# A change to a kernel

A Trainium2 kernel in raw Bass. Each change is traced through the code before it is run; then its result is given, and at the end why.

## The inputs

From the reference program:

~~~python
D_MODEL = 1024
BATCH = 1
SEQ = 512
DEPTH = 1
PLE_DIM = 256
D_MIX = D_MODEL
W_GRP = D_MIX // 4
N_HEADS_GRP = 4
HEAD_DIM = W_GRP // N_HEADS_GRP
GMLP_CHUNK = 128
RGLRU_CONV = 4
RGLRU_C = 8.0
HGRN_CHUNK = 64
POOL_WINDOWS = (2, 4, 8, 16)
D_FF = 2816
FFN_CONV = 3
EPS = 1e-6
COLS_A = 2 * W_GRP
COLS_B = 2 * W_GRP
COLS_C = 4 * W_GRP
COLS_D = W_GRP
OFF_B = COLS_A
OFF_C = OFF_B + COLS_B
OFF_D = OFF_C + COLS_C
D_PROJ = OFF_D + COLS_D
DEPTH_2 = 2
HEAD_DIM_2 = 64
ATTN_Q_HEADS = 8
ATTN_KV_HEADS = 2
ATTN_GROUP = ATTN_Q_HEADS // ATTN_KV_HEADS
ATTN_WIDTH = ATTN_Q_HEADS * HEAD_DIM_2
ATTN_KV_WIDTH = ATTN_KV_HEADS * HEAD_DIM_2
WINDOW = 128
ATTN_BLOCK = 128
RWKV_HEADS = 8
RWKV_WIDTH = RWKV_HEADS * HEAD_DIM_2
DECAY_LORA = 64
ICLR_LORA = 64
GATE_LORA = 128
RWKV_SIZES = (RWKV_WIDTH, RWKV_WIDTH, RWKV_WIDTH, DECAY_LORA, ICLR_LORA, GATE_LORA)
RWKV_COLS = sum(RWKV_SIZES)
RWKV_LN_EPS = 64e-5
RET_HEADS = 8
RET_WIDTH = RET_HEADS * HEAD_DIM_2
RET_CHUNK = 128
def setup_inputs(seed=0):
    out = dict(first_inputs(seed))
    for name, value in second_inputs(seed + 1).items():
        if name != "x":
            out[name + "_2"] = value
    return out
def setup_inputs(seed=0):
    import zlib
    import numpy as np
    out = dict(_drawn_inputs(seed))
    spreads = {}
    factors = {'a_ln_g': 8.0,
     'a_ln_b': 7.787,
     'b_ba': 8.0,
     'b_bx': 8.0,
     'c_norm_g': 5.286,
     'norm2_g': 2.71,
     'norm3_g': 26.327,
     'attn_q_norm_g_2': 8.0,
     'attn_k_norm_g_2': 8.0,
     'attn_sinks_2': 147.906,
     'rwkv_w2_2': 8.0,
     'rwkv_a0_2': 3.614,
     'rwkv_k_k_2': 7.183,
     'rwkv_k_a_2': 5.912,
     'rwkv_lnx_g_2': 6.065,
     'rwkv_lnx_b_2': 5.984,
     'norm2_g_2': 2.706}
    for name, (base, spread) in spreads.items():
        noise = np.random.default_rng([zlib.crc32(name.encode()), seed]).standard_normal(out[name].shape)
        drawn = base * np.exp(spread * noise) if base else spread * noise
        out[name] = jnp.asarray(drawn.astype(out[name].dtype))
    for name, factor in factors.items():
        out[name] = (out[name] * factor).astype(out[name].dtype)
    return out
~~~

## The kernel

This version passes the check below. Parts that the changes do not touch are left out, as marked.

~~~python
from contextlib import ExitStack
import numpy as np
import concourse.bass as bass
from concourse import mybir
F32, F32R, U32 = mybir.dt.float32, mybir.dt.float32r, mybir.dt.uint32
ACT, ALU = mybir.ActivationFunctionType, mybir.AluOpType
AX = mybir.AxisListType
P = 128
T = 512
NT = T // P
D = 1024
DC = D // P
# ... lines 13 to 20 left out
B1_IN, X_OUT, O_PAIRS, PE_PAIRS = 9, 4, 24, 8
FFN_PAIRS = sum(PARTS) + X_OUT * len(PARTS)
B1_PAIRS = B1_IN + 2 * X_OUT + FFN_PAIRS + PE_PAIRS
# ... lines 24 to 58 left out
    lev = [(i[:, None] // (2 * m) == i[None, :] // (2 * m)) & (i[:, None] % (2 * m) < m) & (i[None, :] % (2 * m) >= m)
           for m in (1, 2, 4, 8, 16, 32, 64)]
# ... lines 61 to 80 left out
def build(nc, dram, out):
    ctx = ExitStack()
    with ctx:
# ... lines 84 to 108 left out
        m1 = {}
        for name, shape in (("ta", (2, T)), ("tb", (2, T)), ("tc", (2, T)), ("td", (2, T + 16)), ("te", (2, T)), ("tf", (2, T)),
# ... lines 111 to 115 left out
        att, _ = place("att", (2, 2, 4, P))
# ... lines 117 to 194 left out
        xg_ready, hid_ready = sem("xg_ready"), sem("hid_ready")
        y_ready, x_in, squared = sem("y_ready"), [sem(f"x_in{c}") for c in range(DC)], sem("squared")
# ... lines 197 to 230 left out
        def _(sp):
# ... lines 232 to 254 left out
            load(B1_IN - 2, ("w1_in", "w1_in"), I + 2, from_pair=2); I += B1_IN
# ... lines 256 to 268 left out
                    load(n, (name, name), I, l); I = I + n
                sp.wait_ge(s2["done"], l * NT + NT)
                sp.sem_inc(pe_turn, 1)
                for name, _ in RETAT:
                    sp.dma_start(K[name][:], dram[name]).then_inc(retat_in, 16)
                load(O_PAIRS, ("w2_gate", "w2_o"), I, l); I = I + O_PAIRS
                load(X_OUT, ("w2_out", "w2_out"), I, l); I = I + X_OUT
                for k, n in enumerate(PARTS):
                    load(n, (f"w2_up{k}",) * 2, I, l); I = I + n
                    load(X_OUT, (f"w2_down{k}",) * 2, I, l); I = I + X_OUT
            for c in range(DC):
                sp.wait_ge(x_final, DC * (LAYERS - 1) + c + 1)
                sp.dma_start(out[c], x[:, c, :]).then_inc(stored, 16)
            sp.wait_ge(stored, 16 * DC)
        @block.gpsimd
        def _(pool):
            for s in range(2):
                pool.sem_inc(w_split[s], 1)
            def high_part(s, I, n):
                pool.wait_ge(raw_in[s], 16 * (I + 1))
                pool.wait_ge(hi_done[s], I + 1)
                pool.sem_inc(pool_turn, 1)
                nc.gpsimd.tensor_scalar(w_hi[:, s, 0:n], raw[:, s, 0:n], 1.0, 0.0, ALU.mult, ALU.add).then_inc(w_half[s], 1)
            def low_part(s, I, n):
                pool.wait_ge(slot_done[s], I + 1)
                pool.sem_inc(pool_turn, 1)
                pool.drain()
                nc.gpsimd.tensor_tensor(w_lo[:, s, 0:n], raw[:, s, 0:n], bits(w_hi[:, s, 0:n]),
                                        ALU.subtract).then_inc(w_split[s], 1)
            def split_pair(widths, I):
                for s in range(2):
                    high_part(s, I, widths[s] * P)
                    low_part(s, I, widths[s] * P)
            def split(pairs, widths, I0):
                with pool.Fori(0, pairs) as i:
                    split_pair(widths, I0 + i)
            def ffn_split(I):
                for n in PARTS:
# ... lines 307 to 313 stand in the diff
                lj = m1["td"][:, j, 0:T].rearrange("p (n t) -> p n t", n=NT)
# ... lines 315 to 320 stand in the diff
            pool.sem_inc(s1["kh"], 1)
# ... lines 322 to 328 stand in the diff
            for b in (A, B):
                nc.gpsimd.memset(b[:, :, 0:16], 0.0)
            def kept(dst, src):
                nc.gpsimd.tensor_scalar(dst, src, 1.0, 0.0, ALU.mult, ALU.add)
            def double(dst, src, w, rows, j):
                tt(dst[rows, j, 16:16 + T], src[rows, j, 16:16 + T], src[rows, j, 16 - w:16 - w + T], ALU.add)
            top, low, both = slice(0, HD), slice(HD, P), slice(0, P)
            kept(A[:, :, 16:], z[:, 12:14, :])
            pool.drain()
            double(B, A, 1, both, 0)
            pool.drain()
            double(B, A, 1, both, 1)
            split_pair((4, 4), B1_IN + 1)
            pool.drain()
            kept(A[top, 0, 16:], B[top, 0, 16:])
            pool.drain()
            double(A, B, 2, low, 0)
            pool.drain()
            double(A, B, 2, both, 1)
            pool.drain()
            double(B, A, 4, both, 1)
            split_pair((4, 4), B1_IN + 2)
            pool.drain()
# ... lines 352 to 364 stand in the diff
            with pool.Fori(0, LAYERS) as l:
                I = B1_PAIRS + l * LAYER_PAIRS
                split(RW_PAIRS + 1, (DC, DC), I); I = I + RW_PAIRS
                tl = rw["SCB"][:].rearrange("p h n s t -> p (h n) s t")[:, :, 0, :]
                for j in range(4):
                    high_part(0, I + 2 * j + 1, DC * P)
                    for lev in range(1, 6):
                        if lev == 3:
                            low_part(0, I + 2 * j + 1, DC * P)
                        elif lev == 4:
                            high_part(1, I + 2 * j + 1, DC * P)
                        elif lev == 5:
                            low_part(1, I + 2 * j + 1, DC * P)
                        if lev == 1:
                            pool.wait_ge(s2["scev"], l * 16 + 4 * j + 2)
                        elif lev > 2:
                            pool.wait_ge(s2["y"], l * 40 + 10 * j + 2 * (lev - 2))
                        pool.sem_inc(pool_turn, 1)
                        nc.gpsimd.tensor_tensor(rw["TL"][:, lev % 2].rearrange("p h n t -> p (h n) t"), tl,
                                                K["lev"][:, lev:lev + 1, :].to_broadcast([P, 8, CH]), ALU.mult)
                        pool.drain()
                        pool.sem_inc(s2["tl"], 1)
                    pool.wait_ge(s2["st"], l * 28 + 7 * j + 1)
                    pool.sem_inc(pool_turn, 1)
                    nc.gpsimd.tensor_tensor(x[:, 2 * j:2 * j + 2, :], x[:, 2 * j:2 * j + 2, :],
                                            z_rt[:, 15:16, :].to_broadcast([P, 2, T]), ALU.mult)
                    pool.drain()
                    pool.sem_inc(s2["tl"], 1)
                    split_pair((DC, DC), I + 2 * j + 2)
                split(RET_PAIRS - 2 * NT + AT_PAIRS - 1, (DC, DC), I + 2 * NT + 1); I = I + RET_PAIRS + AT_PAIRS
                split(O_PAIRS, (DC, 4), I); I = I + O_PAIRS
                split(X_OUT, (DC, DC), I); I = I + X_OUT
                ffn_split(I)
        @block.tensor
        def _(pe):
            for s in range(2):
                pe.sem_inc(slot_done[s], 1)
                pe.sem_inc(hi_done[s], 1)
            def mm(o, a, b, first, last, shared=False):
                return nc.tensor.matmul(o, a, b, start=first, stop=last, skip_group_check=shared)
            def slot(s, I, a, chunks, early=False, stat=None):
                hi, lo = a
                if early:
                    pe.wait_ge(w_half[s], I + 1)
                else:
                    pe.wait_ge(w_split[s], I + 2)
                pe.wait_ge(acc_free[s], I + 1)
                pe.sem_inc(pe_turn, 1)
                n = len(chunks)
                for m, v in ((0, hi), (0, lo), (1, hi)):
                    w = (w_hi, w_lo)[m]
                    if early and m == 1:
                        pe.wait_ge(w_split[s], I + 2)
                        pe.sem_inc(pe_turn, 1)
                    for k, c in enumerate(chunks):
                        last = mm(acc[s][:], w[:, s, k * P:(k + 1) * P], v[:, c, :], v is hi and m == 0 and k == 0, m == 1 and k == n - 1)
                    if v is lo:
                        last.then_inc(hi_done[s], 1)
                        if stat is not None:
                            pe.wait_ge(keep_in, load_wait * len(keep_names))
                            stats(stat)
                last.then_inc(slot_done[s], 1)
# ... lines 427 to 458 left out
            def normed(pairs, I, count, stat):
                late(0, I, xg, full, xg_ready, count, early=True)
                stats(stat)
                slot(1, I, xg, full)
                slots(pairs - 1, I + 1, xg, full)
# ... lines 464 to 468 left out
            def hid_slots(I, n, count, ahead=0):
                if not ahead:
                    late(0, I, hid, range(n), hid_ready, count)
                    slot(1, I, hid, range(n))
# ... lines 473 to 491 left out
            def slots(pairs, I0, a, chunks):
                with pe.Fori(0, pairs) as i:
                    for s in range(2):
                        slot(s, I0 + i, a, chunks)
            xg, hid, yy, em = (xg_hi, xg_lo), (hid_hi, hid_lo), (y_hi, y_lo), (emb_hi, emb_lo)
            y1, y2, four = (y1_hi, y1_lo), (y2_hi, y2_lo), range(4)
            full = range(DC)
            def stats(count):
                pe.wait_ge(sumsq_ready, count)
                pe.sem_inc(pe_turn, 1)
                mm(bank[5][:], K["ones"][:], sumsq[:], True, True).then_inc(stat_ready, 1)
            def feed_forward(I, hid0, xg0, stat, ahead=0):
                for k, n in enumerate(PARTS):
                    if k == 0:
                        normed(n, I, xg0, stat)
                    else:
                        slots(n, I, xg, full)
                    I = I + n
                    hid_slots(I, n, hid0 + sum(PARTS[:k]), ahead and ahead - n); I = I + X_OUT
                return I
            def head_sums(o, v):
                return mm(o, K["headones"][:], v, True, True)
            pe.wait_ge(zero_in, 1)
            for _ in range(3):
                mm(bank[5][:], z[:, 17, 0:P], z[:, 17, :], True, True)
            late(0, 0, xg, full, xg_ready, 0)
            slot(1, 0, xg, full, stat=1)
            def pair(i):
                for s in range(2):
                    slot(s, i, xg, full)
            def transposed(b, src):
                for n in range(NT):
                    for c in range(2):
                        last = nc.tensor.transpose(bank[b + n // 2][:, (2 * (n % 2) + c) * P:(2 * (n % 2) + c + 1) * P],
                                                   src[:, c, n * P:(n + 1) * P], K["ident"][:])
                last.then_inc(s1["vT"], 1)
            pair(1)
            pair(2)
            pe.wait_ge(first_in, load_wait * len(FIRST))
            pe.wait_ge(s1["conv"], 1)
            for k, name in enumerate(("wa", "wx")):
                for j in range(2):
                    last = mm(bank[2 + 2 * k + j][:], K[name][:, j, :], m1["ta"][:, j, :], True, True)
            last.then_inc(s1["ri"], 1)
            pair(3)
            slot(0, 4, xg, full)
            pe.wait_ge(s1["z"], 4)
# ... lines 539 to 544 stand in the diff
            for j in range(2):
                for n in range(NT):
                    for p in range(2):
                        h = 2 * j + p
# ... lines 549 to 555 stand in the diff
            for lev in range(8):
                pe.wait_ge(s1["qk"], lev + 1)
                for half in range(2):
                    if count >= 10:
                        pe.wait_ge(s1["sca"], count - 9)
                    elif count >= 2:
                        pe.wait_ge(s1["scev"], count - 1)
                    elif count == 0:
                        pe.wait_ge(s1["gel"], 1)
                    for tile in range(2):
                        for j in range(2):
                            for p in range(2):
                                sl = slice((2 * half + tile) * P, (2 * half + tile + 1) * P)
                                r = slice(p * HD, (p + 1) * HD)
                                kk, qq = (m1[("tc", "th")[lev % 2]], m1[("tb", "tg")[lev % 2]]) if lev < 7 else (m1["te"], z[:, 6:8, :])
                                last = mm(bank[2 * (count % 2) + p][:, (2 * tile + j) * P:(2 * tile + j + 1) * P],
                                          kk[r, j, sl], qq[r, j, sl], True, True)
                    last.then_inc(s1["sc"], 1)
                    count += 1
                if lev == 0:
                    pe.wait_ge(s1["z"], 7)
                    pe.wait_ge(s1["sig"], 1)
                    transposed(4, m1["th"])
                if lev < 3:
                    slot((lev + 1) % 2, 7 + (lev + 1) // 2, xg, full)
                if lev == KH_LEV:
                    pe.wait_ge(s1["kh"], 1)
                    pe.wait_ge(s1["iev"], 1)
                    for n in range(NT - 1):
                        for j in range(2):
                            o = bank[4 + n // 2][:, (2 * (n % 2) + j) * P:(2 * (n % 2) + j + 1) * P]
                            last = nc.tensor.transpose(o, z[:, 8 + j, n * P:(n + 1) * P], K["ident"][:])
                    last.then_inc(s1["khT"], 1)
                if lev == KV_LEV:
                    pe.wait_ge(s1["khv"], 1)
                    for n in range(NT - 1):
                        for j in range(2):
                            last = mm(bank[4 + n // 2][:, (2 * (n % 2) + j) * P:(2 * (n % 2) + j + 1) * P], states(n)[:, j * P:(j + 1) * P],
                                      itok[:, n, j * P:(j + 1) * P], True, True)
                    last.then_inc(s1["kv"], 1)
                if 3 <= lev < 7:
                    if lev == 3:
                        pe.wait_ge(y_ready, 4)
                    for s in range(2 if lev < 6 else 1):
                        slot(s, B1_IN + lev - 3, yy, four)
# ... lines 601 to 607 left out
            for j in range(2):
                for n in range(NT):
                    for p in range(2):
                        h = 2 * j + p
                        last = mm(bank[4 + j][p * HD:(p + 1) * HD, n * P:(n + 1) * P], itok[:, n, h * HD:(h + 1) * HD],
                                  att[:, n // 2, p, 2 * (n % 2) + j, :], False, True, True)
# ... lines 614 to 621 left out
            slot(1, B1_IN + 3, yy, four)
            rest = range(4, DC)
            late(0, B1_IN + X_OUT, yy, rest, y_ready, 4, (2, 3, 0, 1))
            slot(1, B1_IN + X_OUT, yy, rest)
            slots(X_OUT - 1, B1_IN + X_OUT + 1, yy, rest)
            I = feed_forward(B1_IN + 2 * X_OUT, 0, DC, 2, 10)
            late(0, I, xg, full, xg_ready, 2 * DC)
            stats(3)
            slot(1, I, em, range(2))
            with pe.Fori(1, PE_PAIRS) as i:
                slot(0, I + i, xg, full, early=True)
                slot(1, I + i, em, range(2), early=True)
            stats(4)
            with pe.Fori(0, LAYERS) as l:
# ... lines 636 to 679 left out
                def rwkv_pair(j):
# ... lines 681 to 723 left out
                    for lev in range(1, 6):
# ... lines 725 to 742 left out
                        elif lev == 3 and j < 3:
# ... lines 744 to 790 left out
                    for i in range(1, 2 * NT):
# ... lines 792 to 801 left out
                        elif i < 2 * NT - 1 and passes < 96:
# ... lines 803 to 805 left out
                late(0, I, xg, full, xg_ready, DC * (2 * l + 3))
                stats(2 * l + 5)
                slot(1, I, xg, full)
                with pe.Fori(1, 3) as i:
                    for s in range(2):
                        slot(s, I + i, xg, full)
# ... lines 812 to 816 left out
                with pe.Fori(3, RW_PAIRS - 1) as i:
                    for s in range(2):
                        slot(s, I + i, xg, full)
                slot(0, I + RW_PAIRS - 1, xg, full)
                for k in range(3, -1, -1):
                    sums(0, k)
                slot(1, I + RW_PAIRS - 1, xg, full)
# ... lines 824 to 840 left out
                slot(0, I, xg, full)
                slot(1, I, xg, full)
                variance(3)
                slot(0, I + 1, xg, full)
                slot(1, I + 1, xg, full)
                query_sums(0)
                slot(0, I + 2, xg, full)
                after("done", 3, 1, 1)
                query_sums(1)
                slot(1, I + 2, xg, full)
# ... lines 851 to 882 left out
                for n in range(NT):
# ... lines 884 to 889 left out
                    else:
                        slot(0, F, xg, full)
# ... lines 892 to 902 left out
                    slot(1, F, y1, four)
# ... lines 904 to 918 left out
                    slot(0, F + 1, xg, full)
# ... lines 920 to 927 left out
                    slot(1, F + 1, y1, four)
                I = O + 2 * NT
                for n in range(NT):
                    F = I + 2 * n
                    slot(0, F, xg, full)
# ... lines 933 to 935 left out
                    slot(1, F, y2, four)
                    slot(0, F + 1, xg, full)
# ... lines 938 to 944 left out
                    slot(1, F + 1, y2, four)
# ... lines 946 to 958 left out
                slot(0, I, xg, full)
                pe.wait_ge(s4["done"], l * NT + NT)
                pe.sem_inc(pe_turn, 1)
                slot(1, I, y1, four)
                with pe.Fori(1, DC) as j:
                    slot(0, I + j, xg, full)
                    slot(1, I + j, y1, four)
# ... lines 966 to 970 left out
        def _(dve):
# ... lines 972 to 989 left out
            def add_to_x(I0, rounds=None, final=False):
                def low_half(j):
                    dve.wait_ge(hi_ready, rounds + j + 1)
                    tt(sumsq[:], sumsq[:], bank[2 + j % 2][:], ALU.add)
                    tt(xg_lo[:, j, :], bank[j % 2][:], bits(xg_hi[:, j, :]), ALU.subtract).then_inc(xg_ready, 1)
# ... lines 995 to 998 left out
                    tt(x[:, j, :], x[:, j, :], acc[j % 2][:], ALU.add).then_inc(acc_free[j % 2], 1)
                    dve.drain()
                    if final:
                        dve.sem_inc(x_final, 1)
                    if rounds is not None:
                        dve.sem_inc(x_ready, 1)
                        if j > 0:
                            low_half(j - 1)
                if rounds is not None:
                    dve.drain()
                    low_half(DC - 1)
            def scaled(s, I, dst):
                done(s, I)
                return tt(dst, acc[s][:], rstd[:])
            def hidden(j, gate, val, h=None):
                h = ffn["h"][:] if h is None else h
                tt(h, gate, val)
                dve.drain()
                splitted(hid_hi[:, j, :], hid_lo[:, j, :], h).then_inc(hid_ready, 1)
            def swiglu(I, pre0, rounds):
                for k, n in enumerate(PARTS):
                    with dve.Fori(0, n) as i:
                        scaled(0, I + i, ffn["t"][:]).then_inc(acc_free[0], 1)
                        dve.drain()
                        dve.sem_inc(h_pre, 1)
                        scaled(1, I + i, ffn["sq"][:]).then_inc(acc_free[1], 1)
                        dve.drain()
                        dve.wait_ge(h_act, pre0 + i + 1)
                        hidden(i, ffn["act"][:], ffn["sq"][:])
                    I, pre0 = I + n, pre0 + n
                    dve.drain()
                    last = k == len(PARTS) - 1
                    add_to_x(I, rounds if last else None, last); I = I + X_OUT
                return I
            def ms(ap, val=0.0):
                return v.memset(ap, val)
            dve.sem_inc(s3["rev"], 1)
            ms(z[:, 17, :])
# ... lines 1037 to 1042 stand in the diff
                dve.wait_ge(square_in, c + 1)
                tt(sumsq[:], sumsq[:], bank[c % 5][:], ALU.add)
                dve.drain()
                dve.sem_inc(squared, 1)
            for c in range(DC):
                dve.wait_ge(hi_ready, c + 1)
                v.scalar_tensor_tensor(xg_lo[:, c, :], x[:, c, :], K["gains"][:, G_N1, c:c + 1], bits(xg_hi[:, c, :]),
                                       ALU.mult, ALU.subtract).then_inc(xg_ready, 1)
                if c % 2:
                    squares_in(c // 2)
# ... lines 1053 to 1060 stand in the diff
                if s == 1:
                    dve.drain()
                    dve.sem_inc(s1["z"], 1)
            for s in range(2):
                take(0, s, z[:, 2:4, :])
            vtok = z[:, 14:16, :].rearrange("p (s t) c -> p s (t c)", s=1)[:, 0, :].rearrange("p (n c) -> p n c", n=NT)
            itok = z[:, 16:18, :].rearrange("p (s t) c -> p s (t c)", s=1)[:, 0, :].rearrange("p (n c) -> p n c", n=NT)
            vec = K["vec1"]
            def col(k):
                return vec[:, k:k + 1]
            for j in range(2):
                v.tensor_copy(m1["td"][:, j, 16:], z[:, 2 + j, :])
            dve.drain()
            for j in range(2):
                v.tensor_scalar(m1["ta"][:, j, :], m1["td"][:, j, 16:16 + T], col(U_CW + 4 * j + 3), col(U_CB + j), ALU.mult, ALU.add)
            dve.drain()
            for k in range(3):
                for j in range(2):
                    v.scalar_tensor_tensor(m1["ta"][:, j, :], m1["td"][:, j, 13 + k:13 + k + T], col(U_CW + 4 * j + k),
                                           m1["ta"][:, j, :], ALU.mult, ALU.add)
                dve.drain()
                if k == 0:
                    take(1, 0, z[:, 4:6, :])
            dve.sem_inc(s1["conv"], 1)
            lam, lp = vec[:, U_LAM:U_LAM + 2], [sml[:, 8 + 2 * k:10 + 2 * k] for k in range(8)]
            v.tensor_scalar(lp[0], lam, -1.0, 0.0, ALU.mult, ALU.max)
            v.tensor_scalar(lp[1], lam, -1.0, None, ALU.mult)
            dve.drain()
            tt(lp[1], lp[1], lam, ALU.min)
            dve.drain()
            dve.sem_inc(s1["la"], 1)
            take(1, 1, z[:, 4:6, :])
            tt(K["ws"][:], K["ws"][:], mid(K["causal"][:], 4)).then_inc(s1["wm"], 1)
            zf = z[:, 8:10, :]
            take(2, 0, zf)
            dve.wait_ge(s1["ea"], 1)
            v.tensor_scalar(lp[3], lp[2], 2.0, None, ALU.add)
            dve.drain()
# ... lines 1099 to 1103 left out
            ms(lp[5], 1.0 / 19)
# ... lines 1105 to 1115 left out
            take(2, 1, zf)
# ... lines 1117 to 1122 left out
            take(3, 0, m1["tg"])
            dve.wait_ge(s1["sil"], 1)
            v.scalar_tensor_tensor(m1["th"][:], zf, 0.0, m1["tf"][:], ALU.min, ALU.subtract)
            take(3, 1, m1["tg"])
            lf = m1["td"][:, :, 0:T]
# ... lines 1128 to 1131 left out
            def decays(lev):
                m, e = 1 << lev, m1[("tf", "ta")[lev % 2]]
                for j in range(2):
                    lj = lf[:, j, :].rearrange("p (b m) -> p b m", m=2 * m)
                    tt(e[:, j, :].rearrange("p (b m) -> p b m", m=2 * m), lj, lj[:, :, m - 1:m].to_broadcast([P, T // (2 * m), 2 * m]), ALU.subtract)
                dve.drain()
                dve.sem_inc(s1["ex"], 1)
# ... lines 1139 to 1146 left out
            def chosen(lev):
                for half in range(2):
                    dve.wait_ge(s1["sc"], 2 * lev + half + 1)
                    for p in range(2):
                        v.copy_predicated(att[:, half, p], mid(K["hgmask"][:, lev, :], 4), r3(bank[2 * half + p][:], 4))
                    dve.drain()
                    dve.sem_inc(s1["scev"], 1)
            def added(tiles):
                if 0 in tiles:
                    dve.wait_ge(s1["kv"], 1)
                    ms(z[:, 8:10, :])
# ... lines 1158 to 1167 left out
                                                       ALU.mult, ALU.add)
                    dve.drain()
                    dve.sem_inc(s1["st"], 1)
            def partial(i, both=range(2)):
                for s in both:
                    done(s, B1_IN + i)
                    tt(x[:, 2 * i + s, :], x[:, 2 * i + s, :], acc[s][:], ALU.add).then_inc(acc_free[s], 1)
            decays(0)
            take(4, 0, z[:, 0:2, :])
            dve.wait_ge(s1["scan"], 1)
            tt(m1["tb"][:], m1["tb"][:], z[:, 16:18, :])
            dve.drain()
            dve.sem_inc(s1["hx"], 1)
            dve.wait_ge(s1["act1"], 2)
            st = sml[:, 24:48].rearrange("p (n c) -> p n c", n=NT)
            ag = sml[:, 48:56].rearrange("p (n c) -> p n c", n=NT)
            for n in range(NT):
                v.bn_stats(st[:, n, :], vtok[:, n, :])
            dve.drain()
            for n in range(NT):
                v.bn_aggr(ag[:, n, :], st[:, n, :])
            dve.drain()
            dve.sem_inc(s1["lv"], 1)
            take(4, 1, z[:, 0:2, :])
            dve.wait_ge(s1["sqr"], 1)
            for n in range(NT):
                v.tensor_scalar(vtok[:, n, :], vtok[:, n, :], ag[:, n, 0:1], sml[:, n:n + 1], ALU.subtract, ALU.mult)
            dve.drain()
            tt(vtok, vtok, mid(K["lng"][:], NT))
            dve.drain()
            tt(vtok, vtok, mid(K["lnb"][:], NT), ALU.add)
            dve.drain()
            dve.sem_inc(s1["vn"], 1)
            take(5, 0, z[:, 6:8, :])
            dve.wait_ge(s1["rh"], 1)
            tt(m1["ta"][:], m1["ta"][:], m1["tb"][:])
            dve.drain()
# ... lines 1205 to 1212 stand in the diff
            dve.wait_ge(s1["sv"], 1)
            for j in range(2):
                tt(r3(m1["tg"][:, j, :], NT), r3(bank[j][:], NT), mid(K["bs"][:, j, :], NT), ALU.add)
            dve.drain()
            dve.sem_inc(s1["gel"], 1)
            tt(z[:, 0:2, :], m1["tg"][:], z[:, 0:2, :])
            dve.drain()
            dve.wait_ge(s1["qs"], 1)
            for lev in range(7):
                dve.wait_ge(s1["hl"], lev + 1)
                if lev == 1:
# ... lines 1224 to 1250 stand in the diff
            dve.wait_ge(s1["dwy"], 1)
            for j in range(2):
                v.tensor_scalar(m1["tg"][:, j, :], bank[2 + j][:], col(U_DS + j), None, ALU.mult)
# ... lines 1254 to 1265 stand in the diff
            norm_end(2)
            I, pre = B1_IN + 2 * X_OUT, 0
            fw = vec[:, U_FW:U_FW + 6 * FFC].rearrange("p (i s k) -> p i s k", s=2, k=3)
            fb = vec[:, U_FB:U_FB + 2 * FFC].rearrange("p (i s) -> p i s", s=2)
            for k, n in enumerate(PARTS):
                if k == 1:
                    dve.wait_ge(first_in, load_wait * (len(FIRST) + 1))
                    for j in range(2):
                        splitted(emb_hi[:, j, :], emb_lo[:, j, :], emb[:, j, :])
                with dve.Fori(0, n) as i:
                    c = i + sum(PARTS[:k])
                    for s in range(2):
                        pad, cv = ffn["pad"][:, s, :], bank[s][:]
                        if s == 0:
                            dve.wait_ge(h_act, pre + i) if k else None
                        scaled(s, I + i, pad[:, 2:]).then_inc(acc_free[s], 1)
                        dve.drain()
                        v.tensor_scalar(cv, pad[:, 2:], fw[:, bass.ds(c, 1), s, 2], fb[:, bass.ds(c, 1), s], ALU.mult, ALU.add)
                        for d in range(2):
                            dve.drain()
                            v.scalar_tensor_tensor(cv, pad[:, d:d + T], fw[:, bass.ds(c, 1), s, d], cv, ALU.mult, ALU.add)
                        dve.drain()
                        if s == 0:
                            dve.sem_inc(h_pre, 1)
                    dve.wait_ge(h_act, pre + i + 1)
                    hidden(i, ffn["act"][:], bank[1][:], bank[2][:])
                    dve.drain()
                I, pre = I + n, pre + n
                dve.drain()
                add_to_x(I, 2 * DC if k == len(PARTS) - 1 else None); I = I + X_OUT
            norm_end(3)
            ms(sumsq[:])
            ms(sumsq_fin)
            dve.drain()
            def embedding_gate(j):
                scaled(0, I + j, ffn["t"][:]).then_inc(acc_free[0], 1)
                dve.drain()
# ... lines 1303 to 1315 left out
            def low_half(c, count):
                dve.wait_ge(hi_ready, 3 * DC + count)
                v.scalar_tensor_tensor(xg_lo[:, c, :], x[:, c, :], K["gains"][:, G_L, c:c + 1], bits(xg_hi[:, c, :]),
                                       ALU.mult, ALU.subtract).then_inc(xg_ready, 1)
# ... lines 1320 to 1341 left out
            with dve.Fori(0, LAYERS) as l:
# ... lines 1343 to 1366 left out
                def decays(j, step):
                    zr, zk = z_rw[:, j, :], z_rw[:, 4 + j, :]
                    if step == 1:
                        after("sig", j, 1, 1)
                        dve.sem_inc(dve_turn, 1)
                        v.tensor_tensor_scan(Lr, K["reset64"][:], eM, 0.0, ALU.mult, ALU.add)
                        dve.drain()
                    elif step == 2:
                        tt(eM, Lr, eM, ALU.subtract)
                        v.tensor_scalar(rw["end"][:], in_chunks(Lr)[:, :, CH - 1], -DECAY, None, ALU.mult)
                        say("L")
                    elif step == 4:
                        after("sig", j, 1, 1)
                        dve.sem_inc(dve_turn, 1)
                        v.tensor_scalar(kp, ra, -1.0, pcol(V_KA + j, 1), ALU.add, ALU.mult)
                        dve.drain()
                    elif step == 5:
                        v.scalar_tensor_tensor(kp, kp, 1.0, zk, ALU.add, ALU.mult)
                        dve.drain()
                    elif step == 6:
                        v.scalar_tensor_tensor(bon, zr, pcol(V_RK + j, 1), kp, ALU.mult, ALU.mult)
                        say("nrm_in")
# ... lines 1389 to 1423 left out
                def rwkv_pair(j):
                    F = I + 2 * j
                    def take(s, k):
                        scaled(s, F + k, z_rt[:, 4 * j + 2 * k + s, :]).then_inc(acc_free[s], 1)
# ... lines 1428 to 1455 left out
                    take(0, 0)
                    for lev in range(1, 6):
# ... lines 1458 to 1464 left out
                        elif lev == 2:
                            take(1, 0)
                        elif lev == 4 and j > 0:
                            low(j - 1)
                        elif lev == 5:
                            take(0, 1)
                            if j < 3:
                                decays(j + 1, 1)
# ... lines 1473 to 1480 left out
                        elif lev == 3 and j > 0:
                            high(j - 1)
                        elif lev == 4 and j < 3:
                            decays(j + 1, 4)
# ... lines 1485 to 1487 left out
                    if j < 3:
                        for step in (2, 5, 6):
                            decays(j + 1, step)
                    after("dd", j, 1, 7)
                    v.tensor_copy(rw["S"][:, 1, :], bank[2][:, 0:HD])
# ... lines 1493 to 1502 left out
                        v.scalar_tensor_tensor(rw["S"][:, i + 1, :], rw["S"][:, i, :], rw["pc"][:, n, c:c + 1],
                                               bank[2 + c][:, n * HD:(n + 1) * HD], ALU.mult, ALU.add)
# ... lines 1505 to 1509 left out
                    take(1, 1)
                rw_order = (12, 13, 0, 4, 8, 1, 5, 9, 2, 6, 10, 3, 7, 11)
                for i in range(RW_PAIRS):
# ... lines 1513 to 1521 left out
                    if i == 3:
                        for step in range(1, 3):
                            decays(0, step)
                    if i == 4:
                        for step in range(4, 7):
                            decays(0, step)
# ... lines 1528 to 1562 left out
                ms(rt["R"][:])
# ... lines 1564 to 1684 left out
                ms(rstd_fin, 1.0)
# ... lines 1686 to 1688 left out
        def _(act):
# ... lines 1690 to 1765 left out
            act.wait_ge(s1["mlt"], 1)
            fn(m1["tc"][:], z[:, 2:4, :], ACT.Exp, scale=-1.0)
            fn(m1["tb"][:], z[:, 2:4, :], ACT.Tanh)
            table(LOG_EXP)
            act.drain()
            inv = z[:, 16:18, :]
            fn(inv, m1["tb"][:], ACT.Ln, bias=1.0)
            act.drain()
            fn(inv, inv, ACT.Exp, scale=-1.0).then_inc(s1["scan"], 1)
            def decay(lev):
                act.wait_ge(s1["ex"], lev + 1)
                e = m1[("tf", "ta")[lev % 2]]
                fn(e[:], e[:], ACT.Abs)
                act.drain()
                fn(e[:], e[:], ACT.Exp, scale=-1.0).then_inc(s1["hl"], 1)
            decay(0)
            table(GELU)
            act.wait_ge(s1["vT"], 1)
            for b in range(2):
                last = fn(z[:, 14 + b, :], bank[b][:], ACT.Gelu_apprx_tanh)
            last.then_inc(s1["act1"], 1)
            table(LOG_EXP)
            act.wait_ge(s1["lv"], 1)
            ag = sml[:, 48:56].rearrange("p (n c) -> p n c", n=NT)
            rsqrt(sml[:, 0:4], ag[:, :, 1], 1, 0).then_inc(s1["sqr"], 1)
            table(SQRT)
            act.wait_ge(s1["hx"], 1)
            fn(m1["tb"][:], m1["tb"][:], ACT.Sqrt, scale=2.0).then_inc(s1["rh"], 1)
            table(GELU)
            act.wait_ge(s1["z"], 5)
            fn(z[:, 0:2, :], z[:, 0:2, :], ACT.Gelu_apprx_tanh).then_inc(s1["act1"], 1)
            table(SILU)
            act.wait_ge(s1["z"], 6)
            fn(z[:, 6:8, :], z[:, 6:8, :], ACT.Silu).then_inc(s1["qs"], 1)
            table(LOG_EXP)
            decay(1)
            decay(2)
            act.wait_ge(s1["vT"], 2)
# ... lines 1804 to 1817 stand in the diff
                low = [sml[:, at + k * j:at + k * (j + 1)] for j in range(2)]
                mids = [m1["td"][:, j, 0:T].rearrange("p (b m) -> p b m", m=2 * m)[:, :, m - 1] for j in range(2)]
                for j in range(2):
                    fn(low[j], mids[j], ACT.Copy, scale=-1.0)
                act.drain()
                act.wait_ge(s1["qk"], lev - 1)
                e = m1[("tf", "ta")[lev % 2]]
                for j in range(2):
                    for b in range(k):
                        t0 = 2 * m * b
                        fn(e[:, j, t0:t0 + m], m1["td"][:, j, t0:t0 + m], ACT.Exp, scale=-1.0, bias=m1["td"][:, j, t0 + m - 1:t0 + m])
                        last = fn(e[:, j, t0 + m:t0 + 2 * m], m1["td"][:, j, t0 + m:t0 + 2 * m], ACT.Exp, bias=low[j][:, b:b + 1])
                last.then_inc(s1["hl"], 1)
            def corners_of(lev):
                m = 1 << lev
                for half in range(2):
                    act.wait_ge(s1["sc"], 2 * lev + half + 1)
                    for p in range(2):
                        for r in range(0, P, 2 * m):
                            last = fn(att[r:r + m, half, p, :, r + m:r + 2 * m], r3(bank[2 * half + p][r:r + m, :], 4)[:, :, r + m:r + 2 * m], ACT.Copy)
                    last.then_inc(s1["sca"], 1)
            act.wait_ge(s1["scev"], 8)
            corners_of(4)
            act.wait_ge(s1["khT"], 1)
            for n in range(NT - 1):
                last = fn(states(n), bank[4 + n // 2][:, (n % 2) * 2 * P:(n % 2 + 1) * 2 * P], ACT.Copy)
            last.then_inc(s1["khv"], 1)
            corners_of(5)
            table(SILU)
            act.wait_ge(s1["z"], 8)
            fn(z[:, 10:12, :], z[:, 10:12, :], ACT.Silu)
            corners_of(6)
            table(LOG_EXP)
            for j in range(2):
                act.wait_ge(s1["os"], j + 1)
                fn(m1["ta"][:, j, :], bank[4 + j][:], ACT.Square).then_inc(s1["osq"], 1)
            for j in range(2):
# ... lines 1855 to 1886 left out
            with act.Fori(0, LAYERS) as l:
# ... lines 1888 to 1933 left out
                def rwkv_pair(j):
# ... lines 1935 to 1955 left out
                    for lev in range(1, 6):
# ... lines 1957 to 1969 left out
                        elif lev == 3 and j < 3:
# ... lines 1971 to 2086 left out
def lay_out(a):
# ... lines 2088 to 2122 left out
    for l in range(LAYERS):
        w = {k[:-2]: v[l] for k, v in a.items() if k.endswith("_2")}
        s = slots(w["w_in"]).reshape(-1, P, DC * P)
        def take(order):
            return s[np.asarray(order)].reshape(-1, 2, P, DC * P)
        keep("w2_rw", take([18, 19, 6, 10, 14, 7, 11, 15, 8, 12, 16, 9, 13, 17]))
        keep("w2_ret", take([*range(20, 28), *range(32, 36), *range(28, 32)]))
        keep("w2_at", take(range(0, 6)))
# ... lines 2131 to 2163 left out
~~~

## The check

Each version is built for the chip and then run in the instruction-level simulator with its race detector on. The run must end, and the outputs must be finite and agree with the reference within bounds. A version can fail by a data race, a semaphore race, a deadlock, NaN or inf, wrong values, a read of memory that it has not written, or a refusal by the build. The simulator fills memory that was never written with NaN and refuses most reads of bytes that still belong to an earlier tile.

## Change 1, to the kernel above

~~~diff
--- before.py
+++ after.py
@@ -307,7 +307,14 @@
                     split(n, (DC, DC), I); I = I + n
                     split(X_OUT, (n, n), I); I = I + X_OUT
                 return I
-            split(B1_IN, (DC, DC), 0)
+            high_part(0, 0, DC * P)
+            low_part(0, 0, DC * P)
+            high_part(1, 0, DC * P)
+            pool.wait_ge(xg_ready, DC - 1)
+            low_part(1, 0, DC * P)
+            split(B1_IN - 2, (DC, DC), 1)
+            high_part(0, B1_IN - 1, DC * P)
+            low_part(0, B1_IN - 1, DC * P)
             tt = nc.gpsimd.tensor_tensor
             pool.wait_ge(s1["free"], 1)
             for j in range(2):
@@ -315,6 +322,10 @@
                 tt(z[:, 8 + j, :].rearrange("p (n t) -> p n t", n=NT), lj[:, :, P - 1:P].to_broadcast([P, NT, P]), lj, ALU.subtract)
             pool.drain()
             pool.sem_inc(s1["ed"], 1)
+            high_part(1, B1_IN - 1, DC * P)
+            low_part(1, B1_IN - 1, DC * P)
+            high_part(0, B1_IN, 4 * P)
+            low_part(0, B1_IN, 4 * P)
             pool.wait_ge(s1["edx"], 1)
             tt(z[:, 8:10, :], z[:, 8:10, :], m1["te"][:], ALU.mult)
             pool.drain()
@@ -322,7 +333,8 @@
             tt(z[:, 14:16, :], z[:, 14:16, :], z[:, 6:8, :], ALU.mult)
             pool.drain()
             pool.sem_inc(s1["qe"], 1)
-            split_pair((4, 4), B1_IN)
+            high_part(1, B1_IN, 4 * P)
+            low_part(1, B1_IN, 4 * P)
             A, B = (z[:, s:s + 3, :].rearrange("p (s t) c -> p s (t c)", s=1)[:, 0, 0:2 * (T + 16)].rearrange("p (j c) -> p j c", j=2)
                     for s in (3, 0))
             pool.wait_ge(s1["z"], 9)
@@ -352,13 +364,16 @@
             kept(A[top, 1, 16:], B[top, 1, 16:])
             pool.drain()
             double(A, B, 8, low, 1)
+            high_part(0, B1_IN + 3, 4 * P)
+            low_part(0, B1_IN + 3, 4 * P)
             pool.drain()
             tt(A[:, :, 16:], A[:, :, 16:], K["invcnt"][:], ALU.mult)
             pool.drain()
             tt(z[:, 12:14, :], A[:, :, 16:], z[:, 12:14, :], ALU.subtract)
             pool.drain()
             pool.sem_inc(s1["pool"], 1)
-            split_pair((4, 4), B1_IN + 3)
+            high_part(1, B1_IN + 3, 4 * P)
+            low_part(1, B1_IN + 3, 4 * P)
             split(X_OUT, (4, 4), B1_IN + X_OUT)
             I = ffn_split(B1_IN + 2 * X_OUT)
             split(PE_PAIRS, (DC, 2), I)
@@ -539,6 +554,7 @@
             transposed(0, m1["tg"])
             slot(1, 4, xg, full)
             pair(5)
+            slot(0, 6, xg, full)
             pe.wait_ge(s1["vn"], 1)
             pe.wait_ge(s1["wm"], 1)
             vtok = z[:, 14:16, :].rearrange("p a b -> p (a b)").rearrange("p (n c) -> p n c", n=NT)
@@ -549,7 +565,7 @@
                         last = mm(bank[j][p * HD:(p + 1) * HD, n * P:(n + 1) * P], vtok[:, n, h * HD:(h + 1) * HD],
                                   K["ws"][:, h, :], True, True)
             last.then_inc(s1["sv"], 1)
-            pair(6)
+            slot(1, 6, xg, full)
             slot(0, 7, xg, full)
             itok = z[:, 16:18, :].rearrange("p (s t) c -> p s (t c)", s=1)[:, 0, :].rearrange("p (n c) -> p n c", n=NT)
             count = 0
@@ -1037,6 +1053,8 @@
             ms(sumsq[:])
             dve.drain()
             dve.sem_inc(zero_in, 1)
+            ms(m1["td"][:])
+            ms(att[:])
             dve.wait_ge(gain_in, load_wait * len(gain_names))
             dve.drain()
             def squares_in(c):
@@ -1053,8 +1071,6 @@
             for c in range(DC // 2, DC):
                 squares_in(c)
             norm_end(1)
-            ms(m1["td"][:])
-            ms(att[:])
             dve.wait_ge(first_in, load_wait * len(FIRST))
             def take(i, s, dst):
                 scaled(s, i, dst[:, s, :]).then_inc(acc_free[s], 1)
@@ -1205,8 +1221,8 @@
             for j in range(2):
                 v.tensor_tensor_scan(m1["tb"][:, j, :], m1["tc"][:, j, :], m1["ta"][:, j, :], 0.0, ALU.mult, ALU.add)
             dve.drain()
+            take(5, 1, z[:, 6:8, :])
             decays(1)
-            take(5, 1, z[:, 6:8, :])
             tt(z[:, 4:6, :], m1["tb"][:], z[:, 4:6, :])
             take(6, 0, m1["th"])
             dve.wait_ge(s1["act1"], 3)
@@ -1224,27 +1240,27 @@
                     dve.wait_ge(s1["vT"], 2)
                 decayed(lev)
                 dve.sem_inc(s1["qk"], 2 if lev == 6 else 1)
-                if 0 < lev < 5:
-                    chosen(lev - 1)
                 if lev == 0:
                     take(6, 1, m1["th"])
-                if lev < 3:
-                    decays(lev + 2)
-                    for j in ((2, 3), (0,), (1,))[lev]:
+                elif lev < 3:
+                    take(7, lev - 1, z[:, 10:12, :])
+                elif lev < 5:
+                    take(8, lev - 3, z[:, 12:14, :])
+                else:
+                    partial(lev - 5)
+                if 0 < lev < 4:
+                    decays(lev + 1)
+                    for j in ((2, 3), (0,), (1,))[lev - 1]:
                         splitted(y_hi[:, j, :], y_lo[:, j, :], z[:, (0, 1, 4, 5)[j], :])
                         dve.drain()
                         dve.sem_inc(y_ready, 1)
-                if lev < 2:
-                    take(7, lev, z[:, 10:12, :])
-                elif lev < 4:
-                    take(8, lev - 2, z[:, 12:14, :])
-                elif lev < 6:
-                    partial(lev - 4)
+                if lev < 4:
+                    chosen(lev)
             added(range(NT - 1))
             partial(2)
-            partial(3, range(1))
             dve.wait_ge(s1["sca"], 6)
             chosen(7)
+            partial(3, range(1))
             for j in range(2):
                 dve.wait_ge(s1["osq"], j + 1)
                 v.scalar_tensor_tensor(m1["tb"][:, j, :], bank[4 + j][:], col(U_CN + j), z[:, 10 + j, :], ALU.mult, ALU.mult)
@@ -1254,12 +1270,12 @@
             dve.drain()
             for j in range(2):
                 splitted(y_hi[:, 6 + j, :], y_lo[:, 6 + j, :], m1["tg"][:, j, :]).then_inc(y_ready, 1)
-            partial(3, range(1, 2))
             for j in range(2):
                 dve.wait_ge(s1["o"], j + 1)
                 tt(m1["tb"][:, j, :], m1["tb"][:, j, :], m1["ta"][:, j, :])
                 dve.drain()
                 splitted(y_hi[:, 4 + j, :], y_lo[:, 4 + j, :], m1["tb"][:, j, :]).then_inc(y_ready, 1)
+            partial(3, range(1, 2))
             dve.drain()
             ms(ffn["pad"][:, :, 0:2])
             add_to_x(B1_IN + X_OUT, DC)
@@ -1804,14 +1820,14 @@
             for b in range(2):
                 last = fn(z[:, 16 + b, :], bank[4 + b][:], ACT.Copy)
             last.then_inc(s1["iev"], 1)
-            decay(3)
-            decay(4)
             act.wait_ge(s1["ed"], 1)
             fn(z[:, 8:10, :], z[:, 8:10, :], ACT.Exp)
             fn(z[:, 14:16, :], m1["td"][:, :, 0:T], ACT.Exp)
             for j in range(2):
                 last = fn(sml[:, 56 + 4 * j:60 + 4 * j], r3(m1["td"][:, j, 0:T], NT)[:, :, P - 1], ACT.Exp)
             last.then_inc(s1["edx"], 1)
+            decay(3)
+            decay(4)
             for lev, at in ((5, 8), (6, 24)):
                 m = 1 << lev
                 k = T // (2 * m)
~~~

### Trace

1. The diff, hunk by hunk.
- Pool: `split(B1_IN, ...)` is unrolled, gains `pool.wait_ge(xg_ready, DC - 1)`, and ends after slot 0 of pair 8. The `s1["ed"]` work follows.
- Pool: slot 1 of pair 8 and slot 0 of pair 9 go between `ed` and the `edx` wait. Slot 1 of pair 9 follows `qe`. Pair 12 is divided around the pooling.
- PE: `slot(0, 6)` moves ahead of the `vn` wait.
- DVE: the memsets of `td` and `att` move to the start, and `take(5, 1)` goes before `decays(1)`.
- DVE level loop: `take`, `partial`, `decays`, the y splits and `chosen` shift between levels.
- DVE tail: both halves of `partial(3)` move later.
- ACT: the `ed` exponentials go before `decay(3)` and `decay(4)`.

2. Pool start. Does the `xg_ready` wait close a cycle? DVE raises it after `hi_ready` and the squares, none of which shows a need for the weights' low part. The pairs covered are 0, 1..7, and slot 0 of 8, so each slot is still split once and in order. `low_part(1, 0)` needs `slot_done[1]` at 1, which PE's initial increment gives.

3. Pool around `ed`. `low_part(0, 8)` needs `slot_done[0] >= 9`, which is `slot(0, 7)`, ahead of PE's level loop. `high_part(1, 8)` and `low_part(1, 8)` need `slot(1, 7)`, issued at level 0. `low_part(0, 9)` needs `slot(0, 8)` from level 1. PE first needs slot 1 of pair 8 at level 2, after those. The producer of `s1["free"]` is left out and is not guessed at.

4. ACT. `ed` now precedes `decay(3)`. DVE reaches levels 0 to 2 with hl 1..3 from `decay(0)`..`decay(2)`, so ACT's wait does not stop the PE levels that pool needs. `z[14:16]` is overwritten by `Exp` after `act.wait_ge(s1["vT"], 2)`. PE raises that after the `sv` matmuls have read vtok, and its matmuls complete in program order. `sml[56:64]` is apart from `at` 8..24 and 24..32. This move shows no conflict.

5. PE `slot(0, 6)`. It needs `acc_free[0] >= 7`, given by `take(5, 0)`. DVE issues that after raising `vn` and needs only `slot(0, 5)` from `pair(5)`. `slot(1, 6)` needs `acc_free[1] >= 7`, from `take(5, 1)`, which stands before the `sv` wait. No cycle.

6. Early memsets. `td` pads are read after later drains. Whether `place` overlays `td` or `att` on something live during the first norm is decided in omitted lines.

7. Level loop, accumulators.
- Level 0: `take(6, 1)`, then `chosen(0)` waits sc 2.
- Level 1: `take(7, 0)` gives `acc_free[0] = 9` for `slot(0, 8)`, and `decays(2)` gives ex 3.
- Level 2: `take(7, 1)` releases `slot(1, 8)`.
- Level 3: `take(8, 0)`, y_ready reaches 4, then sc 8.
- Level 4: `take(8, 1)` releases `slot(1, 9)`.
- Level 5: `partial(0)` releases pair 10. Level 6: `partial(1)` releases pair 11. `partial(2)` then releases pair 12 slot 0.
The loop runs through without a cycle.

8. Pool's windows A and B overwrite z rows 0..5 after `s1["z"] >= 9`. The count reaches 9 at `take(8, 1)`, level 4. The last split source, row 5, is read at level 3, with a drain. That order holds.

9. Score operands. PE reads `m1[("tc", "th")[lev % 2]]` and `m1[("tb", "tg")[lev % 2]]`. So `decayed(lev)` refills what the scores of lev - 2 read. What orders the two on DVE?
- Levels 2..5: `chosen(lev - 2)` has waited sc 2*(lev - 2) + 2 in an earlier trip. For level 5 that is `chosen(3)`, sc 8.
- Level 6 refills tc and tb, read by PE level 4, whose completions are sc 9 and 10. `chosen` stops at 3, so no sc wait covers it.

10. In the old code, level 5 ran `partial(1)`: `done(s, B1_IN + 1)` for pair 10. PE issues pair 10 at level 4 after that level's scores, and matmuls complete in order, so pair 10 done meant level 4's scores done. Now level 5 runs `partial(lev - 5)` = `partial(0)`, pair 9, which PE issues at level 3, before the scores of level 4. The old ordering edge moved to level 6, after `decayed(6)`.

11. Does another wait replace it? Level 6 waits hl 7. ACT's step for level 6 waits `qk` at `lev - 1` = 5, a DVE increment, and nothing on sc. ACT's first sc wait for level 4 is in `corners_of(4)`, after both hl increments. The `if lev == 1` wait is on vT. Acc waits before `decayed(6)` reach only slot_done of pair 9. PE's own waits (`qk` 5, scev 7 and 8) let level 4 start but never tell DVE that it ended. The body of `decayed` is left out. A sc wait inside it would close this; the printed lines have none.

12. Timing. After `slot(1, 9)` PE goes straight to 16 score matmuls of level 4. DVE needs one add for `partial(0)`, then hl 7, which ACT can already have given. It then writes `tb` and `tc` while PE may still read them.

13. Tail. `partial(3, range(1))` follows `chosen(7)`, whose scores follow `slot(0, 12)`. Of the `partial` calls, that slot needs only those up to `partial(2)`. `partial(3, range(1, 2))` precedes `add_to_x`, and `slot(1, 13)` waits its acc_free. PE's printed order allows this.

14. Weighing. Slot counts, y splits and ACT order close on printed lines. The open fault is the refill of `tb` and `tc` at level 6 against PE's level 4 reads, whose ordering edge went with `partial(1)`. The forecast is a data race there, with doubt because `decayed` may hold its own wait.

Verdict before the run: it fails with a data race (chance of passing: 45 in 100).

### Result

The version failed with a data race.

~~~text
RaceCondition: Single-core race (core 0)
WRITE(m1_tb_80) without proper synchronization with prior op READ(m1_tb_80) which is PE instruction #561, but this WRITE is only synchronized with PE instructions through #560.
Prior Instruction I-2560 :  PE Matmult wait:S[b1_scev]>=7 out=[dt.float32@bank0_set:[[512, 128], [1, 128]]] in=[dt.float32@m1_tb_80_set:[[1024, 64], [1, 128]], dt.float32@m1_tc_81_set:[[1024, 64], [1, 128]]] start_tensor_calc=True stop_tensor_calc=True tile_size=(64, 128) tile_position=(0, 0) 
Current Instruction I-9064 : DVE TensorTensor wait:S[b1_hl]>=7 out=[dt.float32@m1_tb_80_set+64:[[1024, 128], [128, 8], [1, 64]]] in=[dt.float32@m1_tf_84_set+64:[[1024, 128], [128, 8], [1, 64]], dt.float32@z_76_set+3136:[[9216, 128], [128, 8], [1, 64]]] op=AluOpType.mult 
~~~

## Trying a fix

Step 9 found this, with steps 10 and 11. I-9064, waiting `hl` >= 7, is `decayed(6)` writing `tb`; I-2560, waiting `scev` >= 7, is level 4's first score half (count 8), PE #561. A wait for `sc` 10 before that refill covers `tb` and `tc`.

~~~diff
--- before.py
+++ after.py
@@ -1239,4 +1239,6 @@
                 if lev == 1:
                     dve.wait_ge(s1["vT"], 2)
+                if lev == 6:
+                    dve.wait_ge(s1["sc"], 10)
                 decayed(lev)
                 dve.sem_inc(s1["qk"], 2 if lev == 6 else 1)
~~~

Levels 0 to 4 raise `sc` ten times, so the wait covers both level 4 halves. Those halves need `qk` 5 and `scev` 7 and 8, all given by DVE before level 6, so no cycle shows. Levels 2 to 5 are covered by `chosen`. The early memsets, whose placement is left out, and the later `partial(3)` calls might still hide a second fault. Chance of passing: 84 in 100.

The patched version failed with a data race.

~~~text
RaceCondition: Serialization hazard (Pool instruction with Q7 core 0 reading SBUF partitions 64-79 then Pool instruction with Q7 core 4 reading SBUF partitions 64-79): the earlier instruction is Pool instruction #68 and engine Pool is only synchronized with Pool instructions through #67 when the current instruction issues; two Q7 cores both reading, or both writing, the same 16 SBUF partitions at the same time can corrupt data and hang the Pool engine (seen on trn2 hardware). Make the Pool engine wait for the earlier instruction's completion before it issues the current one.
Earlier instruction:
I-1013 :  PL TensorTensor out=[dt.float32@z_76_set+591904:[[9216, 64], [1, 512]]] in=[dt.float32@z_76_set+590368:[[9216, 64], [1, 512]], dt.float32@z_76_set+590360:[[9216, 64], [1, 512]]] op=AluOpType.add 
Current instruction:
[cut]
~~~

### A second try, on top of the first

The first fault is gone; the run now shows another that it hid. Pool I-1013, #68, writes `z` at 591904: 64 * 9216 for partition 64, then 2080 = 1536 + 528 + 16, which is `A[low, 1, 16:]`. Its inputs at 544 and 536 are `B` with w = 8, so it is `double(A, B, 8, low, 1)`, where Q7 core 0 serves partitions 64-79. The current instruction is cut; the next Pool compute in the code is the `tensor_scalar` of `high_part(0, B1_IN + 3, 4 * P)`, likely starting at partition 0, where core 4 serves them. Change 1 put that call ahead of the drain. Pool has to wait for #68 before it issues, so a drain goes between the two. The other `low` call already has a drain before the next instruction.

~~~diff
--- before.py
+++ after.py
@@ -365,4 +365,5 @@
             pool.drain()
             double(A, B, 8, low, 1)
+            pool.drain()
             high_part(0, B1_IN + 3, 4 * P)
             low_part(0, B1_IN + 3, 4 * P)
~~~

The added drain completes the add on partitions 64-127 before the slot 0 split issues on all partitions. It is local to Pool, raises no count and waits on no other engine, so it brings no cycle. The drain after `low_part` stays. What remains is a further fault in the tail or around the left-out lines, since the run may have stopped before reaching them. Chance of passing: 83 in 100.

The patched version passed the check.

The pass confirms both waits together: neither fault shows, and no third one or cycle appears; it was not run on a chip. This is a cure, since each wait orders the accesses at fault. It gives up the overlap of `decayed(6)` with level 4's scores, and of the last `low` doubling with the slot 0 split. The slot 0 split, `high_part` and `low_part` together, could instead stand after the `pool.drain()` that follows `low_part`; the high part alone could not, as `low_part` reads `w_hi`. No run tested the drain alone.

## Why change 1 failed

Engines are ordered only by semaphores, as the Trainium skill's overview says. In the original, `partial(1)` at level 5 waited for pair 10, which PE issues after level 4's scores; the skill on TensorE says matmuls complete in program order, so that wait covered them. On a chip the race is equally real, and late score matmuls could read level 6 operands (not run).

The second fault has its own rule. In a Pool compute instruction the Q7 cores are counted from the operand's start partition, so a `low` operand and a full one give the same 16 partitions to different cores. The skill's GPSIMD page says that consecutive Pool instructions are no barrier between those cores. The hazard is real on trn2. The message cuts the current instruction, so its name is inferred: the `tensor_scalar` of `high_part(0, B1_IN + 3, 4 * P)` is the only Pool compute between `double(A, B, 8, low, 1)` and the next drain, which stands inside `low_part`. Before the change, `pool.drain()` stood directly after `double(A, B, 8, low, 1)`.

The trace in hindsight. The forecast was right, and for a real cause. Steps 9 to 11 decided it: level 6 against level 4, sc 9 and 10 waited by nothing on DVE before `decayed(6)`, and the edge lost from `partial(1)`.

Step 14 counts one open fault, but there were two. Step 1 notes that pair 12 is divided around the pooling, yet no step compares the start partitions of the `low` doubling and the split now placed after it.

Step 8 is false in "The last split source, row 5, is read at level 3": j is 1 there, so row 1; row 5 is read at level 1. Its order still holds, as z 9 comes at level 4.

Step 12 is false in "DVE needs one add for `partial(0)`": the default `both=range(2)` makes two adds, each behind a `done`.

Step 11's doubt about a sc wait inside the left-out `decayed` is settled by the first message: none covers #561. Steps 3 and 6 left `s1["free"]` and `place` open; the patched version keeps the `s1["free"]` order and the early memsets, so neither fails this check.

To carry over. When work on a shared accumulator moves to a later trip of a ping-pong loop, list which reads on the other engine its completion wait also covered, and check each buffer refill up to the last level, beyond the trips where the explicit score wait stops.
